# A change to a kernel

A Trainium2 kernel in raw Bass. Each change is traced through the code before it is run; then its result is given, and at the end why.

## The inputs

From the reference program:

~~~python
D_MODEL = 1024
BATCH = 1
SEQ = 256
DEPTH = 1
DEC_BATCH = 1
DEC_SEQ = 64
PAST_LEN = 512
CHUNK = 64
N_META = 16
Q_BLOCK = 128
M_HEADS = 4
M_DK = D_MODEL // M_HEADS
M_DV = D_MODEL // M_HEADS
M_QK = M_HEADS * M_DK
M_V = M_HEADS * M_DV
CONV_W = 4
A_HEADS = 8
NOPE_DIM = 128
ROPE_DIM = 64
V_HEAD = 128
Q_LORA = 3 * D_MODEL // 8
KV_LORA = D_MODEL // 4
ROPE_THETA = 10000.0
ATTN_SCALE = (NOPE_DIM + ROPE_DIM) ** -0.5
N_EXPERTS = 32
TOP_K = 4
D_FF = D_MODEL
SWIGLU_LIMIT = 7.0
SWIGLU_ALPHA = 1.702
MOE_BLOCK = 128
EPS = 1e-6
IN_SIZES = (2 * M_QK, M_V, M_V, M_HEADS, M_HEADS, Q_LORA, KV_LORA, ROPE_DIM, D_MODEL, D_MODEL)
IN_SPLITS = tuple(int(s) for s in np.cumsum(IN_SIZES)[:-1])
D_IN = int(sum(IN_SIZES))
kernel_name = 'hybrid_mlstm_mla_moe_stream_step'
~~~

The reference program's inputs, by name, type and shape:

~~~text
x_prompt: float32 [1, 256, 1024]
x_sample: float32 [1, 64, 1024]
cache_kv_latent: float32 [1, 1, 512, 256]
cache_k_rope: float32 [1, 1, 512, 64]
state_mlstm_C: float32 [1, 1, 4, 256, 256]
state_mlstm_n: float32 [1, 1, 4, 256]
state_mlstm_m: float32 [1, 1, 4]
state_conv: float32 [1, 1, 3, 2048]
meta_tokens: float32 [16, 1024]
g_mix_norm: float32 [1, 1024]
w_in: float32 [1, 1024, 6856]
b_if: float32 [1, 8]
w_conv: float32 [1, 4, 2048]
b_conv: float32 [1, 2048]
g_mh_norm: float32 [1, 1024]
w_proj_a: float32 [1, 1024, 1024]
g_q_norm: float32 [1, 384]
g_kv_norm: float32 [1, 256]
w_uq: float32 [1, 384, 1536]
w_uk: float32 [1, 256, 8, 128]
w_uv: float32 [1, 256, 8, 128]
w_proj_b: float32 [1, 1024, 1024]
w_out: float32 [1, 1024, 1024]
g_ffn_norm: float32 [1, 1024]
w_router: float32 [1, 1024, 32]
b_router: float32 [1, 32]
w_gate_up: float32 [1, 32, 1024, 2048]
b_gate_up: float32 [1, 32, 2048]
w_down: float32 [1, 32, 1024, 1024]
b_down: float32 [1, 32, 1024]
g_final_norm: float32 [1024]
~~~

## The kernel

This version passes the check below. Parts that the changes do not touch are left out, as marked.

~~~python
import concourse.bass as bass
import numpy as np
from concourse import mybir
from contextlib import ExitStack
F32 = mybir.dt.float32
I32 = mybir.dt.int32
U32 = mybir.dt.uint32
ALU = mybir.AluOpType
ACT = mybir.ActivationFunctionType
AX = mybir.AxisListType
D = 1024
KD = D // 128
TS, TM, TX = 64, 16, 256
TP = TM + TX
NT = TS + TP
PAST = 512
ROWS = [(0, 128), (128, 128), (256, NT - 256)]
CHUNKS = [(0, 64), (64, 16)] + [(80 + 64 * c, 64) for c in range(4)]
KEYS = [(64, 128), (192, 128), (320, 16), (0, 64)]
MH, AH = 4, 8
NOPE, ROPE, KVL, QL = 128, 64, 256, 384
NE, TOPK, BLK = 32, 4, 64
MAXB = NE + NT * TOPK // BLK
NB1 = MAXB + 2
SCALE = float(np.float32((NOPE + ROPE) ** -0.5))
EPS = 1e-6
LIMIT, ALPHA = 7.0, 1.702
NEG = -1e30
CONST_AT = {}
# ... lines 30 to 34 left out
CONST_N = _at
def constants():
    c = np.zeros((128, CONST_N), np.float32)
    def put(name, a):
        o, n = CONST_AT[name]
        c[:a.shape[0], o:o + n] = a
    put("ident", np.eye(128))
    put("ones", np.ones((128, 128)))
    put("below", np.triu(np.ones((128, 128)), 1))
    half = ROPE // 2
    pos = np.concatenate([TM + PAST + np.arange(TS), np.arange(TP)]).astype(np.float32)
    freq = np.float32(10000.0) ** (-np.arange(half, dtype=np.float32) / np.float32(half))
    ang = (pos[None, :] * freq[:, None].astype(np.float32)).astype(np.float32)
    put("cos", np.concatenate([np.cos(ang), np.cos(ang)]))
    put("sin", np.concatenate([-np.sin(ang), np.sin(ang)]))
    put("swap", np.roll(np.eye(ROPE), half, axis=0))
    mask = np.zeros((64, NT))
    for c0, n in CHUNKS:
# ... lines 53 to 58 left out
    put("expert", np.tile(np.arange(NE), (128, 1)))
    put("block", np.tile(np.arange(NB1), (128, 1)))
    put("lane", np.arange(128)[:, None] - 32 * np.arange(4)[None, :])
    return c
PANELS = (["ifq", "kv"] + [f"qk{i}" for i in range(4)] + ["v0", "v1", "o0", "o1", "uq0", "uq1", "ukuv"]
          + [f"g{i}" for i in range(4)] + ["pa0", "pa1", "pb0", "pb1", "wo0", "wo1"])
SLOT = 4096
UPSLOT, DNSLOT = [4, 5, 3, 0], [1, 2]
def by_chunk(pair, h, src):
    return [(pair[:, TS * h:TS * h + TS], src[:, 0:TS]),
            (pair[:, 2 * TS + TM * h:2 * TS + TM * h + TM], src[:, TS:TS + TM]),
            (pair[:, 2 * (TS + TM):2 * NT].rearrange("p (c h t) -> p c h t", c=4, h=2)[:, :, h, :],
             src[:, TS + TM:NT].rearrange("p (c t) -> p c t", c=4))]
def units(hp):
    return [(hp, c) for c in range(6)]
def job_list():
# ... lines 75 to 94 left out
    for hp in range(4):
# ... lines 96 to 100 left out
        for n in range(len(u) + 2):
            if n < len(u):
                j += [("sc",) + u[n] + (p,) for p in range(2 if u[n][1] == 0 else 1)]
            if n >= 2:
                j += [("ol",) + u[n - 2]]
            if 1 <= n <= len(u):
                j += [("pT",) + u[n - 1] + (p,) for p in range(2 if u[n - 1][1] == 0 else 1)]
        j += [("ov", hp, h) for h in (0, 1)]
    j += [("g", i) for i in range(16)]
# ... lines 110 to 115 left out
JOBS = job_list()
JOB = {name: n for n, name in enumerate(JOBS)}
assert len(JOB) == len(JOBS)
def qcol(col):
    return col if col < TS else col + 3
def build(nc, i, o, x_rows_dram, y_rows_dram):
    with ExitStack() as ctx:
        def sb(name, shape, dt=F32):
            return ctx.enter_context(nc.sbuf_tensor(name, shape, dt))
        def sem(name):
            return ctx.enter_context(nc.semaphore(name))
# ... lines 127 to 152 left out
        def cst(name, rows=128):
            at, n = CONST_AT[name]
            return const[0:rows, at:at + n]
        def r3(ap, a):
            return ap.rearrange("p (a b) -> p a b", a=a)
# ... lines 158 to 176 left out
        R_IG, R_LF, R_B, R_A, R_MX, R_WI, R_DN, R_WK = (rows4[:, n, :] for n in range(8))
# ... lines 178 to 184 left out
        C = r3(r_c[:, 0:2056], 8)
# ... lines 186 to 208 left out
        def small(n, rows=128):
            a = tab_at[0]
            tab_at[0] += n
            assert tab_at[0] <= 16 * (NT + 3)
            return r_qk[0:rows, a:a + n]
# ... lines 214 to 229 left out
        be = small(NB1)
        bei = small(NB1)
        nbi = small(2)
        firsti = small(NE)
        pick = r3(small(4 * BLK), 4)
        xg = r3(r_kv[:, 0:512], 8)
        hidT = r3(r_kv[:, 512:1024], 4)
        gt = r_kv[:, 1024:1536]
        up = r_kv[:, 2048:2560]
        sg = r_o[:, 0:512]
        gateT = r_o[0:NE, 1024:1024 + NT]
        hid = r_v[:, 0:512]
        xrow = r_v[0:BLK, 1216:2240]
        yrow = r_xt[:, 1280:1792]
        def up_w(k):
            at = UPSLOT[k // 2] * SLOT + 2 * D * (k % 2)
            return ring[:, at:at + 2 * D]
        def dn_w(j):
            at = DNSLOT[j // 2] * SLOT + 2 * D * (j % 2)
            return ring[:, at:at + 2 * D].rearrange("p (h f) -> p h f", h=2)
        V_GMIX, V_BCONV, V_WCONV, V_GMH, V_GQ, V_GKV, V_N0 = 0, 8, 24, 88, 96, 99, 101
        NVEC = 109
        banks = [ctx.enter_context(nc.psum_tensor(f"bank{b}", [128, 512], F32)) for b in range(8)]
        bank_full = [sem(f"bank_full{b}") for b in range(8)]
        bank_free = [sem(f"bank_free{b}") for b in range(8)]
        def bank(name):
            return banks[JOB[name] % 8]
        def filled(eng, *name):
            n = JOB[name]
            eng.wait_ge(bank_full[n % 8], n // 8 + 1)
        def taken(eng, *name):
            n = JOB[name]
            eng.wait_ge(bank_free[n % 8], n // 8 + 1)
# ... lines 263 to 265 left out
        slot_in = [sem(f"slot_in{n}") for n in range(4)]
        up_in = [sem(f"up_in{n}") for n in range(8)]
        dn_in = [sem(f"dn_in{n}") for n in range(4)]
        (rms_v, rms_s, xn_ready, cq_ready, kv_ready, kr_ready, low_v, low_s, conv_done, sig_ready, qk_ready,
         tail_done, pad_set, ones_set, n_set, lg_d, lg_a, gates_x, gates4, wprev_ready, e_ready, q_scaled, hs_v, hs_s,
# ... lines 271 to 276 left out
        m_glu, gates_set = sem("m_glu"), sem("gates_set")
        (m_xrow, m_gath, m_xg, m_gt, m_sig, m_hid, m_yrow, m_gate, m_up, m_down, m_store, m_dve, m_pick, m_turn, m_hidT,
         fin_v, fin_ss, fin_s, fin_out, all_out) = map(sem, (
             "m_xrow", "m_gath", "m_xg", "m_gt", "m_sig", "m_hid", "m_yrow", "m_gate", "m_up", "m_down", "m_store",
             "m_dve", "m_pick", "m_turn", "m_hidT", "fin_v", "fin_ss", "fin_s", "fin_out", "all_out"))
        m_rows_in, m_read = sem("m_rows_in"), sem("m_read")
        desti_set, blocks_out, x_sent = sem("desti_set"), sem("blocks_out"), sem("x_sent")
        yrow_free, zero_set, rows_zeroed = sem("yrow_free"), sem("zero_set"), sem("rows_zeroed")
        fin_y = [sem(f"fin_y{t}") for t in range(3)]
        dve_step, act_step = sem("dve_step"), sem("act_step")
        def pslot(p, n):
            return ring[:, (p % 4) * SLOT:(p % 4) * SLOT + n]
# ... lines 289 to 300 left out
        for p, name in enumerate(PANELS):
# ... lines 302 to 309 left out
            elif name[:2] == "uq":
                PV[name] = r3(pslot(p, 3 * 768), 3)
                c = int(name[2])
                loads[name] = [(PV[name], i["w_uq"][0].rearrange("(k p) c -> p k c", p=128)[
                    :, :, 768 * c:768 * c + 768])]
            else:
                v = pslot(p, 4096)
                PV["uk"], PV["uv"] = r3(v[:, 0:2048], 2), r3(v[:, 2048:4096], 2)
# ... lines 318 to 331 left out
        def panel_here(eng, name):
            eng.wait_ge(slot_in[PANELS.index(name) % 4], need[name])
# ... lines 334 to 337 left out
        def _(sp):
# ... lines 339 to 359 left out
            sp.dma_start(b_if[:, :], i["b_if"].rearrange("a (j h) -> h (a j)", h=4),
                         allow_slow_non_contiguous=True).then_inc(ld_mem, 16)
            sp.dma_start(mst[:, 0:1], i["state_mlstm_m"].rearrange("a b h -> h (a b)"),
                         allow_slow_non_contiguous=True).then_inc(ld_mem, 16)
            sp.dma_start(C[:, :, 0:256], i["state_mlstm_C"][0, 0].rearrange("h (b p) e -> p (h b) e", p=128)
                         ).then_inc(ld_mem, 16)
# ... lines 366 to 382 left out
            sp.dma_start(x1[0:80, 2, :], i["x_prompt"][0, 176:256, :]).then_inc(ld_x1, 16)
            sp.dma_start(up_w(0), gu[:, 0, 0, :]).then_inc(up_in[0], 16)
            sp.dma_start(up_w(1), gu[:, 0, 1, :]).then_inc(up_in[1], 16)
            sp.dma_start(up_w(2), gu[:, 0, 2, :]).then_inc(up_in[2], 16)
            sp.dma_start(up_w(3), gu[:, 0, 3, :]).then_inc(up_in[3], 16)
            filled(sp, "yb", 7)
            sp.dma_start(g_ffn_b, i["g_ffn_norm"].broadcast_to([128, D])).then_inc(ld_late, 16)
            sp.dma_start(up_w(4), gu[:, 0, 4, :]).then_inc(up_in[4], 16)
            sp.dma_start(up_w(5), gu[:, 0, 5, :]).then_inc(up_in[5], 16)
            sp.dma_start(up_w(6), gu[:, 0, 6, :]).then_inc(up_in[6], 16)
            sp.dma_start(up_w(7), gu[:, 0, 7, :]).then_inc(up_in[7], 16)
            sp.wait_ge(stored, 16 * 14)
            sp.dma_start(bd_rows, i["b_down"][0]).then_inc(ld_late, 16)
# ... lines 396 to 400 left out
            for j in range(4):
                sp.dma_start(dn_w(j), dn[:, 0, :, j, :]).then_inc(dn_in[j], 16)
            sp.wait_ge(moe_tab, 1)
            with sp.Fori(1, NE) as e:
                before = sp.value_load(firsti[0:1, bass.ds(e, 1)].bitcast(I32), min_val=0, max_val=MAXB)
                for k in range(8):
                    sp.wait_ge(m_up, before * 7 + min(k, 6) + 1)
                    sp.dma_start(up_w(k), gu[:, bass.ds(e, 1), k, :].rearrange("p a f -> p (a f)")
                                 ).then_inc(up_in[k], 16)
                for j in range(4):
                    sp.wait_ge(m_down, before * 4 + j + 1)
                    sp.dma_start(dn_w(j), dn[:, bass.ds(e, 1), :, j, :].rearrange("p a h f -> p (a h) f")
                                 ).then_inc(dn_in[j], 16)
        @block.tensor
        def _(pe):
            def begin(*name):
                n = JOB[name]
                if n >= 8:
                    pe.wait_ge(bank_free[n % 8], n // 8)
                return banks[n % 8]
            def end(ins, *name):
                ins.then_inc(bank_full[JOB[name] % 8], 1)
            def group(out, pairs, **kw):
                for n, (l, r) in enumerate(pairs):
                    ins = pe.matmul(out, l, r, start=(n == 0), stop=(n == len(pairs) - 1), **kw)
                return ins
            def turn(out, src):
                return pe.transpose(out, src, ident[0:src.shape[0], 0:src.shape[0]])
            pe.wait_ge(ld_const, 16)
            pe.wait_ge(ld_vec, 192)
            b = begin("vecT")
            end(turn(b[:, 0:NVEC], vec_rows[0:NVEC, :]), "vecT")
            b = begin("convT")
            end(turn(b[:, 0:48], conv_rows[:, :]), "convT")
            for t, (c0, n) in enumerate(ROWS):
                pe.wait_ge(xn_ready, t + 1)
                for s in range(2):
                    b = begin("xT", t, s)
                    for k in range(4):
                        ins = turn(b[:, n * k:n * k + n], xn_rows[0:n, t, 128 * (4 * s + k):128 * (4 * s + k) + 128])
                    end(ins, "xT", t, s)
            def project(name, panel, at, m, src=xT, kk=KD):
                b = begin(*name)
                end(group(b[0:m, 0:NT], [(PV[panel][:, k, at:at + m], src[:, k, :]) for k in range(kk)]), *name)
# ... lines 445 to 463 left out
            for n in range(16):
                if n == 8:
                    pe.wait_ge(kv_ready, 2)
                    pe.wait_ge(kr_ready, 1)
                    for t, (c0, m) in enumerate(KEYS):
                        b = begin("kvrow", t)
                        turn(b[0:m, 0:128], lat[:, 0, c0:c0 + m])
                        turn(b[0:m, 128:256], lat[:, 1, c0:c0 + m])
                        end(turn(b[0:m, 256:320], krT[:, c0:c0 + m]), "kvrow", t)
                panel_here(pe, f"qk{n // 4}")
                project(("qk", n), f"qk{n // 4}", 128 * (n % 4), 128)
# ... lines 475 to 482 left out
            for c, (c0, m) in enumerate(CHUNKS):
                for q, row in enumerate((R_A, R_DN, R_WK)):
                    at = 12 * c + 4 * q
                    ins = turn(b[0:m, at:at + 4], row[:, c0:c0 + m])
            end(ins, "cols")
            for n in range(8):
# ... lines 489 to 491 left out
            b = begin("convrow")
            end(turn(b[0:96, 0:128], tail[:, :, :, :].rearrange("p a b c -> p (a b c)")), "convrow")
            for n in range(8):
                panel_here(pe, f"o{n // 4}")
# ... lines 496 to 499 left out
            def heads_turned(c):
                m = CHUNKS[c][1]
                pe.wait_ge(hn_ready, c + 1)
                b = begin("hT", c)
                for k in range(8):
                    ins = turn(b[:, 64 * k:64 * k + m],
                               num[0:m, c % 2, k // 2, 128 * (k % 2):128 * (k % 2) + 128])
                end(ins, "hT", c)
            for c, (c0, m) in enumerate(CHUNKS):
                q0 = qcol(c0)
                for s in range(2):
                    b = begin("krow", c, s)
                    for k in range(4):
                        ins = turn(b[0:m, 128 * k:128 * k + 128], qk[:, 8 + 4 * s + k, q0:q0 + m])
                    end(ins, "krow", c, s)
                for s in range(2):
                    b = begin("vrow", c, s)
                    for k in range(4):
                        ins = turn(b[0:m, 128 * k:128 * k + 128], vT[:, 4 * s + k, c0:c0 + m])
                    end(ins, "vrow", c, s)
                b = begin("s", c)
# ... lines 521 to 529 left out
                if c == 0:
                    pe.wait_ge(ones_set, 1)
                    pe.wait_ge(ld_mem, 64)
                    pe.wait_ge(n_set, 1)
                else:
                    for n in range(8):
                        taken(pe, "upd", c - 1, n)
# ... lines 537 to 547 left out
                if c in (0, 5):
                    for n in range(8):
                        taken(pe, "upd", c, n)
                    b = begin("nT", c)
                    end(turn(b[0:8, 0:128], C[:, :, 256]), "nT", c)
                if c:
                    heads_turned(c - 1)
            heads_turned(5)
            pe.wait_ge(ld_cache, 32)
            for t in range(4):
                b = begin("cacheT", t)
                turn(b[:, 0:128], cache_row[:, t, 0:128])
                turn(b[:, 128:256], cache_row[:, t, 128:256])
                end(turn(b[0:64, 256:384], cache_row[:, t, 256:320]), "cacheT", t)
            for t in range(4):
                taken(pe, "cacheT", t)
                taken(pe, "kvrow", t)
            panel_here(pe, "ukuv")
            for hp in range(4):
                b = begin("ukT", hp)
                for h in (0, 1):
                    for r in (0, 1):
                        at = 128 * (2 * hp + h)
                        ins = turn(b[:, 256 * h + 128 * r:256 * h + 128 * r + 128], PV["uk"][:, r, at:at + 128])
                end(ins, "ukT", hp)
                w = f"uq{hp // 2}"
# ... lines 574 to 591 left out
                def scores(hp, c):
                    c0, m = CHUNKS[c]
                    ql_ = [qlat[:, r, 2 * c0:2 * c0 + 2 * m] for r in (0, 1)]
                    qr_ = qr[:, 2 * c0:2 * c0 + 2 * m]
                    parts = [(cache_lat, 0, PAST, cache_kr), (lat, 0, TS, krT)] if c == 0 else \
                        [(lat, TS, c0 + m - TS, krT)]
                    for p, (kl, k0, n, kr_) in enumerate(parts):
                        b = begin("sc", hp, c, p)
                        end(group(b[0:2 * m, 0:n], [(ql_[r], kl[:, r, k0:k0 + n]) for r in (0, 1)]
                                  + [(qr_, kr_[:, k0:k0 + n])]), "sc", hp, c, p)
                def key_tiles(c):
                    if c == 0:
                        return [(0, k, 128, cache_row[:, k, :]) for k in range(4)] + [(1, 4, TS, kvrow[:, 3, :])]
                    n = sum(CHUNKS[c]) - TS
                    return [(0, k, min(128, n - 128 * k), kvrow[:, k, :]) for k in range((n + 127) // 128)]
                def turn_probs(hp, c):
                    u, m, sizes = 6 * hp + c, CHUNKS[c][1], key_tiles(c)
                    pr = prob[0:2 * m, u % 2, :]
                    pe.wait_ge(pnorm, u + 1)
                    for p in range(sizes[-1][0] + 1):
                        b = begin("pT", hp, c, p)
                        for pp, k, n, _ in sizes:
                            if pp == p:
                                ins = turn(b[0:n, 128 * (k % 4):128 * (k % 4) + 2 * m], pr[:, 128 * k:128 * k + n])
                        end(ins, "pT", hp, c, p)
                def attend(hp, c):
                    u, m, sizes = 6 * hp + c, CHUNKS[c][1], key_tiles(c)
                    pt = pT[:, u % 2, :, :]
                    for p in range(sizes[-1][0] + 1):
                        taken(pe, "pT", hp, c, p)
                    b = begin("ol", hp, c)
                    for r in (0, 1):
                        ins = group(b[:, 128 * r:128 * r + 2 * m],
                                    [(row[0:n, 128 * r:128 * r + 128], pt[0:n, k, 0:2 * m]) for _, k, n, row in sizes])
                    end(ins, "ol", hp, c)
# ... lines 627 to 642 left out
                project(("g", n), f"g{n // 4}", 128 * (n % 4), 128)
            for c in range(6):
                taken(pe, "hT", c)
            for n in range(8):
                panel_here(pe, f"pa{n // 4}")
                project(("ya", n), f"pa{n // 4}", 128 * (n % 4), 128, oT)
            for hp in range(4):
                for h in (0, 1):
                    taken(pe, "ov", hp, h)
            for n in range(8):
                panel_here(pe, f"pb{n // 4}")
                project(("yb", n), f"pb{n // 4}", 128 * (n % 4), 128, ovT)
            pe.wait_ge(mix_a, 8)
            for t, (c0, m) in enumerate(ROWS):
                for s in range(2):
                    panel_here(pe, f"wo{s}")
                    b = begin("out", t, s)
                    end(group(b[0:m, :], [(mixed[:, k, c0:c0 + m], PV[f"wo{s}"][:, k, :]) for k in range(8)]),
                        "out", t, s)
            for t, (c0, m) in enumerate(ROWS):
                pe.wait_ge(x2_ready, t + 1)
                for s in range(2):
                    b = begin("x2T", t, s)
                    for k in range(4):
                        ins = turn(b[:, m * k:m * k + m], x2[0:m, t, 128 * (4 * s + k):128 * (4 * s + k) + 128])
                    end(ins, "x2T", t, s)
            pe.wait_ge(ld_late, 64)
            for t, (c0, m) in enumerate(ROWS):
                for s in range(2):
                    taken(pe, "x2T", t, s)
                b = begin("lg", t)
                end(group(b[0:m, 0:NE], [(x2T[:, k, c0:c0 + m], w_rt[:, k, :]) for k in range(8)]), "lg", t)
            pe.wait_ge(chosen_set, 3)
            for t, (c0, m) in enumerate(ROWS):
                b = begin("pos", t)
                pairs = [(cst("ones")[0:ROWS[s][1], 0:m], chosen[0:ROWS[s][1], s, :]) for s in range(t)]
                pairs += [(cst("below")[0:m, 0:m], chosen[0:m, t, :])]
                end(group(b[0:m, 0:NE], pairs), "pos", t)
            b = begin("cnt")
            end(group(b[:, 0:NE], [(cst("ones")[0:n, :], chosen[0:n, t, :]) for t, (_, n) in enumerate(ROWS)]), "cnt")
            for t, (c0, m) in enumerate(ROWS):
                pe.wait_ge(gates_set, t + 1)
                b = begin("gT", t)
                end(turn(b[0:NE, 0:m], gmat[0:m, t, :]), "gT", t)
            for t, (c0, m) in enumerate(ROWS):
                taken(pe, "gT", t)
                for s in range(2):
                    b = begin("bd", t, s)
                    end(group(b[0:m, :], [(gateT[:, c0:c0 + m], bd_rows[:, 512 * s:512 * s + 512])]), "bd", t, s)
            xt_bank, ht_bank, gate_bank, up_bank, out_bank = (banks[n] for n in range(5))
            def tokens_turned():
                for k in range(8):
                    ins = turn(xt_bank[:, BLK * k:BLK * k + BLK], xrow[:, 128 * k:128 * k + 128])
                ins.then_inc(m_gath, 1)
            pe.wait_ge(moe_tab, 1)
            taken(pe, "cnt")
            for t in range(3):
                taken(pe, "pos", t)
                for s in range(2):
                    taken(pe, "bd", t, s)
            nb = pe.value_load(nbi[0:1, 0:1].bitcast(I32), min_val=NE, max_val=MAXB)
            pe.wait_ge(m_xrow, 16)
            tokens_turned()
            def half(bank, t):
                return bank[BLK * t:BLK * t + BLK, :]
            def bias(b):
                pe.wait_ge(m_pick, b + 1)
                for q in range(4):
                    pe.matmul(half(gate_bank if q < 2 else up_bank, q % 2), pick[:, q, :], bgu[:, :],
                              start=True, stop=False, skip_group_check=True)
            bias(0)
            with pe.Fori(0, nb) as b:
                e = pe.value_load(bei[0:1, bass.ds(b, 1)].bitcast(I32), min_val=0, max_val=NE - 1)
                pe.wait_ge(m_xg, b + 1)
                for k in range(6):
                    pe.wait_ge(up_in[k], 16 * e + 16)
                    w = up_w(k)
                    for q in range(4):
                        ins = pe.matmul(half(gate_bank if q < 2 else up_bank, q % 2), xg[:, k, :],
                                        w[:, 512 * q:512 * q + 512], start=False, stop=False, skip_group_check=True)
                    ins.then_inc(m_up, 1)
                for k in (6, 7):
                    pe.wait_ge(up_in[k], 16 * e + 16)
                for bank_, q0, done in ((gate_bank, 0, m_gate), (up_bank, 2, m_up)):
                    for k in (6, 7):
                        for t in range(2):
                            ins = pe.matmul(half(bank_, t), xg[:, k, :],
                                            up_w(k)[:, 512 * (q0 + t):512 * (q0 + t) + 512], start=False,
                                            stop=(k == 7), skip_group_check=True)
                    ins.then_inc(done, 1)
                pe.wait_ge(m_xrow, 16 * b + 32)
                pe.sem_inc(m_rows_in, 1)
                tokens_turned()
                pe.wait_ge(m_read, b + 1)
                bias(b + 1)
                pe.wait_ge(m_hid, b + 1)
                for j in range(4):
                    ins = turn(ht_bank[:, 128 * j:128 * j + 128], hid[:, 128 * j:128 * j + 128])
                ins.then_inc(m_turn, 1)
                pe.wait_ge(m_hidT, b + 1)
                pe.wait_ge(yrow_free, b + 1)
                for j in range(4):
                    pe.wait_ge(dn_in[j], 16 * e + 16)
                    w = dn_w(j)
                    for h in range(2):
                        for t in range(2):
                            ins = pe.matmul(half(out_bank, t), hidT[:, j, BLK * h:BLK * h + BLK],
                                            w[:, h, 512 * t:512 * t + 512], start=(j == 0 and h == 0),
                                            stop=(j == 3 and h == 1), skip_group_check=True)
                    ins.then_inc(m_down, 1)
        @block.scalar
        def _(act):
            steps = [0]
            def step(ins):
                steps[0] += 1
                ins.then_inc(act_step, 1)
                act.wait_ge(act_step, steps[0])
            def take(ins, *name):
                n = JOB[name]
                ins.then_inc(bank_free[n % 8], 1)
                act.wait_ge(bank_free[n % 8], n // 8 + 1)
            def signal(ins, s, v):
                ins.then_inc(s, 1)
                act.wait_ge(s, v)
            def copy(out, src, scale=1.0):
                return act.activation(out, src, ACT.Copy, scale=scale)
            act.wait_ge(ld_x, 80)
            for t, (_, n) in enumerate(ROWS):
                signal(act.activation(xn_rows[0:n, t, :], x_rows[0:n, t, :], ACT.Square, accum_out=ss[0:n, t:t + 1]),
                       rms_s, t + 1)
            for t, (_, n) in enumerate(ROWS):
                act.wait_ge(rms_v, t + 1)
                signal(act.activation(ss[0:n, t:t + 1], ss[0:n, t:t + 1], ACT.Sqrt), rms_s, 4 + t)
            filled(act, "vecT")
            take(copy(vec[:, 0:NVEC], bank(("vecT",))[:, 0:NVEC]), "vecT")
            filled(act, "convT")
            take(copy(convst[:, :, :], bank(("convT",))[:, 0:48].rearrange("p (j c) -> p j c", j=3)), "convT")
            for n in range(3):
                filled(act, "cq", n)
                signal(act.activation(sq[:, n, :], bank(("cq", n))[:, 0:NT], ACT.Square), cq_ready, n + 1)
                take(copy(cq[:, n, :], bank(("cq", n))[:, 0:NT], vec[:, V_GQ + n:V_GQ + n + 1]), "cq", n)
            for n in range(2):
                filled(act, "ckv", n)
                signal(act.activation(sq[:, 3 + n, :], bank(("ckv", n))[:, 0:NT], ACT.Square), cq_ready, n + 4)
                take(copy(lat[:, n, :], bank(("ckv", n))[:, 0:NT]), "ckv", n)
            filled(act, "kr")
            take(copy(kr_raw, bank(("kr",))[0:64, 0:NT]), "kr")
            for n, r in enumerate((rq, rk)):
                act.wait_ge(low_v, n + 1)
                signal(act.activation(r, r, ACT.Sqrt), low_s, n + 1)
            act.wait_ge(lg_d, 1)
            signal(act.activation(R_MX, R_A, ACT.Exp), lg_a, 1)
            act.wait_ge(lg_d, 2)
            signal(act.activation(R_MX, R_MX, ACT.Ln), lg_a, 2)
            act.wait_ge(gates_x, 1)
            step(act.activation(R_WI, R_WI, ACT.Exp, scale=-1.0))
            step(act.activation(R_DN, R_DN, ACT.Exp, scale=-1.0))
            signal(act.activation(R_WK, R_WK, ACT.Exp), gates4, 1)
            def sigmoid_qk(n):
                act.wait_ge(conv_done, n + 1)
                if n >= 2:
                    act.wait_ge(qk_ready, n - 1)
                signal(act.activation(sig[:, n % 2, :], qk[:, n, :], ACT.Sigmoid), sig_ready, n + 1)
            act.wait_ge(pad_set, 1)
            for n in range(16):
                if n == 8:
                    for t, (c0, m) in enumerate(KEYS):
                        filled(act, "kvrow", t)
                        take(copy(kvrow[0:m, t, :], bank(("kvrow", t))[0:m, 0:320]), "kvrow", t)
                filled(act, "qk", n)
                if n >= 2:
                    act.wait_ge(conv_done, n - 1)
                    act.wait_ge(tail_done, n - 1)
                p = bank(("qk", n))
                step(copy(u_pad[:, n % 2, 0:3], convst[:, :, n]))
                step(copy(u_pad[:, n % 2, 3:67], p[:, 0:64]))
                take(copy(u_pad[:, n % 2, 70:342], p[:, 64:NT]), "qk", n)
                if n:
                    sigmoid_qk(n - 1)
            sigmoid_qk(15)
# ... lines 823 to 838 left out
            for c, (c0, m) in enumerate(CHUNKS):
                if c:
                    taken(act, "s", c - 1)
                for h in range(4):
                    signal(act.activation(wexp[0:m, h, 0:m], emat[0:m, h, c0:c0 + m], ACT.Exp,
                                          bias=colT[0:m, c, 0, h:h + 1]), e_ready, 4 * c + h + 1)
                if c >= 2:
                    filled(act, "upd", c - 2, 7)
# ... lines 847 to 876 left out
            for hp in range(4):
                filled(act, "ukT", hp)
                take(copy(ukT[:, :, :], bank(("ukT", hp))[:, :].rearrange("p (h r) -> p h r", h=2)), "ukT", hp)
                for n in range(4):
                    filled(act, "ql", hp, n)
                    for j, (dst, src) in enumerate(by_chunk(qlat[:, n % 2, :], n // 2, bank(("ql", hp, n))[:, 0:NT])):
                        if j < 2:
                            step(copy(dst, src))
                        else:
                            take(copy(dst, src), "ql", hp, n)
                for c in range(7):
                    if c < 6:
                        u, m = 6 * hp + c, CHUNKS[c][1]
                        act.wait_ge(pmax, u + 1)
                        if u >= 2:
                            filled(act, "pT", (u - 2) // 6, (u - 2) % 6, 1 if (u - 2) % 6 == 0 else 0)
                        parts = [(0, PAST), (PAST, TS)] if c == 0 else [(0, CHUNKS[c][0] + m - TS)]
                        for p, (at, n) in enumerate(parts):
                            take(act.activation(prob[0:2 * m, u % 2, at:at + n], bank(("sc", hp, c, p))[0:2 * m, 0:n],
                                                ACT.Exp, bias=st[0:2 * m, u % 2, 3:4], scale=SCALE,
                                                accum_out=st[0:2 * m, u % 2, 4 + p:5 + p]), "sc", hp, c, p)
                    if c:
# ... lines 899 to 904 left out
                        if c == 1:
                            take(copy(pT[:, u % 2, 0:4, :], p), "pT", hp, 0, 0)
                            filled(act, "pT", hp, 0, 1)
                            take(copy(pT[0:64, u % 2, 4, :], bank(("pT", hp, 0, 1))[0:64, 0:128]), "pT", hp, 0, 1)
                        else:
                            f, rest = n // 128, n % 128
                            if f:
# ... lines 912 to 935 left out
            act.wait_ge(moe_tab, 1)
            nb = act.value_load(nbi[0:1, 0:1].bitcast(I32), min_val=NE, max_val=MAXB)
            def tokens():
                return copy(xg[:, :, :], banks[0][:, :].rearrange("p (k s) -> p k s", k=8))
            act.wait_ge(m_gath, 1)
            signal(tokens(), m_xg, 1)
            with act.Fori(0, nb) as b:
                act.wait_ge(m_gt, b + 1)
                act.activation(sg, gt, ACT.Sigmoid, scale=ALPHA).then_inc(m_sig, 1)
                act.wait_ge(m_gath, b + 2)
                tokens().then_inc(m_xg, 1)
                act.wait_ge(m_turn, b + 1)
                copy(hidT[:, :, :], banks[1][:, :].rearrange("p (j s) -> p j s", j=4)).then_inc(m_hidT, 1)
                act.wait_ge(m_down, 4 * b + 4)
                copy(yrow, banks[4][:, :]).then_inc(m_yrow, 1)
                act.wait_ge(m_yrow, b + 1)
# ... lines 952 to 960 left out
        def _(dve):
            steps = [0]
            def step(ins):
                steps[0] += 1
                ins.then_inc(dve_step, 1)
                dve.wait_ge(dve_step, steps[0])
            def take(ins, *name):
                n = JOB[name]
                ins.then_inc(bank_free[n % 8], 1)
                dve.wait_ge(bank_free[n % 8], n // 8 + 1)
            def signal(ins, s, v):
                ins.then_inc(s, 1)
                dve.wait_ge(s, v)
            def ts(out, a, s1, op0, s2=None, op1=ALU.bypass):
                return dve.tensor_scalar(out, a, s1, s2, op0, op1)
            def tt(out, a, b, op):
                return dve.tensor_tensor(out, a, b, op)
            def stt(out, a, s, b, op0, op1):
                return dve.scalar_tensor_tensor(out=out, in0=a, scalar=s, in1=b, op0=op0, op1=op1)
# ... lines 980 to 1028 left out
            for c, (c0, m) in enumerate(CHUNKS):
                s, e = slice(c0, c0 + m), slice(c0 + m - 1, c0 + m)
                step(dve.tensor_tensor_scan(R_MX[:, s], R_A[:, s], R_A[:, s], mst[:, c:c + 1], ALU.max, ALU.max))
                new = 8 if c == 0 else c + 1
                step(tt(mst[:, new:new + 1], R_B[:, e], R_MX[:, e], ALU.add))
                step(ts(R_WI[:, s], R_MX[:, s], mst[:, c:c + 1], ALU.subtract))
                step(ts(R_WK[:, s], R_A[:, s], R_MX[:, e], ALU.subtract))
            signal(tt(R_DN, R_B, R_MX, ALU.add), gates_x, 1)
            def silu(n):
                dve.wait_ge(sig_ready, n + 1)
                signal(stt(qk[:, n, :], qk[:, n, :], 1.0 if n < 8 else 1.0 / 16, sig[:, n % 2, :],
                           ALU.mult, ALU.mult), qk_ready, n + 1)
            for n in range(16):
                taken(dve, "qk", n)
                u = u_pad[:, n % 2, :]
                def w(j):
                    return vec[:, V_WCONV + 16 * j + n:V_WCONV + 16 * j + n + 1]
# ... lines 1046 to 1065 left out
            def heads_out(c):
                c0, m = CHUNKS[c]
                filled(dve, "hT", c)
                take(tt(oT[:, :, c0:c0 + m],
                        bank(("hT", c))[:, :].rearrange("p (k t) -> p k t", k=8)[:, :, 0:m],
                        oT[:, :, c0:c0 + m], ALU.mult), "hT", c)
            dve.wait_ge(wprev_ready, 4)
            for c, (c0, m) in enumerate(CHUNKS):
# ... lines 1074 to 1080 left out
                for h in range(4):
                    q = qk[:, 2 * h:2 * h + 2, q0:q0 + m]
                    ins = tt(q, q, wib[:, h:h + 1, c0:c0 + m].broadcast_to([128, 2, m]), ALU.mult)
                    if h < 3:
                        step(ins)
                    else:
                        signal(ins, q_scaled, c + 1)
                for h in range(4):
# ... lines 1089 to 1099 left out
                for n in range(8):
                    filled(dve, "upd", c, n)
                    p = bank(("upd", c, n))[:, 0:257]
                    if c == 1:
                        take(dve.tensor_copy(C[:, n, :], p), "upd", c, n)
                    else:
                        take(stt(C[:, n, :], C[:, n, :], wprev[:, n // 2, c:c + 1], p, ALU.mult, ALU.add),
                             "upd", c, n)
# ... lines 1108 to 1110 left out
                for h in range(4):
                    ins = ts(num[0:m, c % 2, h, 0:256], num[0:m, c % 2, h, 0:256], hs[0:m, 5, h:h + 1], ALU.mult)
                    if h < 3:
                        step(ins)
                    else:
                        signal(ins, hn_ready, c + 1)
                if c:
                    heads_out(c - 1)
            heads_out(5)
            for hp in range(4):
                for h in (0, 1):
# ... lines 1122 to 1128 left out
                    for j, ((dst, a), (_, b)) in enumerate(zip(by_chunk(qr, h, qx[:, h, :]), by_chunk(qr, h, qtmp))):
                        ins = tt(dst, a, b, ALU.add)
                        if j < 2:
                            step(ins)
                        else:
                            signal(ins, q_ready, 2 * hp + h + 1)
                for c in range(8):
                    if c < 6:
                        u, m = 6 * hp + c, CHUNKS[c][1]
                        s = st[0:2 * m, u % 2, :]
                        parts = [PAST, TS] if c == 0 else [CHUNKS[c][0] + m - TS]
                        for p, n in enumerate(parts):
                            filled(dve, "sc", hp, c, p)
# ... lines 1142 to 1145 left out
                    if 1 <= c <= 6:
                        u, (c0, m) = 6 * hp + c - 1, CHUNKS[c - 1]
                        n = PAST + TS if c == 1 else c0 + m - TS
                        s = st[0:2 * m, u % 2, :]
                        for p in range(2 if c == 1 else 1):
                            taken(dve, "sc", hp, c - 1, p)
                        if c == 1:
# ... lines 1153 to 1156 left out
                    if c >= 2:
# ... lines 1158 to 1160 left out
                        for r in (0, 1):
                            ins = dve.tensor_copy(olat[:, r, :, c0:c0 + m],
                                                  p[:, r, :].rearrange("p (h t) -> p h t", h=2))
                            if r:
                                take(ins, "ol", hp, c - 2)
                            else:
                                step(ins)
            for n in range(8):
# ... lines 1169 to 1207 left out
            cnt = bank(("cnt",))[:, 0:NE]
            step(ts(nblk, cnt, float(BLK), ALU.is_gt, 1.0, ALU.add))
            more = range(2 * BLK, NT, BLK)
            for n in more:
                ins = stt(nblk, cnt, float(n), nblk, ALU.is_gt, ALU.add)
                if n == more[-1]:
                    take(ins, "cnt")
                else:
                    step(ins)
            step(dve.tensor_tensor_scan(pend, cst("ones")[:, 0:NE], nblk, 0.0, ALU.mult, ALU.add))
            step(tt(start, pend, nblk, ALU.subtract))
            for t, (_, m) in enumerate(ROWS):
                step(stt(posm[0:m, t, :], start[0:m, :], float(BLK), posm[0:m, t, :], ALU.mult, ALU.add))
                for k in range(4):
                    step(dve.tensor_tensor_reduce(t32[0:m, :], onehot[0:m, t, k, :], posm[0:m, t, :], 1.0, 0.0,
# ... lines 1223 to 1228 left out
            step(ts(be, be, float(NE - 1), ALU.min))
            step(dve.tensor_copy(bei[0:1, :].bitcast(I32), be[0:1, :]))
            step(ts(start[0:1, :], start[0:1, :], 1.0, ALU.subtract, 0.0, ALU.max))
            step(dve.tensor_copy(firsti[0:1, :].bitcast(I32), start[0:1, :]))
            signal(dve.tensor_copy(nbi[0:1, 0:1].bitcast(I32), pend[0:1, NE - 1:NE]), moe_tab, 1)
            for t, (_, m) in enumerate(ROWS):
                dve.wait_ge(gate_e, t + 1)
# ... lines 1236 to 1239 left out
                for k in (1, 2, 3):
                    ins = stt(g, onehot[0:m, t, k, :], gate[0:m, t, k:k + 1], g, ALU.mult, ALU.add)
                    if k < 3:
                        step(ins)
                    else:
                        signal(ins, gates_set, t + 1)
            for t, (c0, m) in enumerate(ROWS):
# ... lines 1247 to 1253 left out
            dve.wait_ge(stored, 16 * 14)
            nb = dve.value_load(nbi[0:1, 0:1].bitcast(I32), min_val=NE, max_val=MAXB)
            dve.wait_ge(moe_tab, 1)
            lane = cst("lane").unsqueeze(2).broadcast_to([128, 4, BLK])
            signal(ts(pick[:, :, :], lane, be[:, 0:1], ALU.is_equal), m_pick, 1)
            with dve.Fori(0, nb) as b:
                dve.wait_ge(m_gate, b + 1)
                ts(gt, banks[2][:, :], LIMIT, ALU.min).then_inc(m_gt, 1)
                ts(pick[:, :, :], lane, be[:, bass.ds(dve.snap(b + 1), 1)], ALU.is_equal).then_inc(m_pick, 1)
                dve.wait_ge(m_up, 7 * b + 7)
                ts(up, banks[3][:, :], LIMIT, ALU.min, -LIMIT, ALU.max).then_inc(m_read, 1)
                dve.wait_ge(m_sig, b + 1)
# ... lines 1266 to 1268 left out
                dve.wait_ge(m_dve, b + 1)
                stt(hid, up, 1.0, gt, ALU.add, ALU.mult).then_inc(m_hid, 1)
                dve.wait_ge(m_hid, b + 1)
                dve.wait_ge(m_pick, b + 2)
                dve.wait_ge(moe_tab, 1)
                dve.nop()
            for t, (_, m) in enumerate(ROWS):
                dve.wait_ge(fin_y[t], 64)
                for k in range(4):
                    y = ring[0:m, (4 * t + k) * D:(4 * t + k + 1) * D]
                    ins = stt(x1[0:m, t, :], y, gate[0:m, t, k:k + 1], x1[0:m, t, :], ALU.mult, ALU.add)
                    if k < 3:
                        step(ins)
                    else:
                        signal(ins, fin_v, 2 * t + 1)
                r = ss[0:m, 12 + t:13 + t]
# ... lines 1285 to 1290 left out
        def _(pool):
            pool.memset(u_pad[:, :, 67:70], 0.0).then_inc(pad_set, 1)
            zero = r_c[0:BLK, 3084:3084 + D]
            pool.memset(zero, 0.0).then_inc(zero_set, 1)
            pool.wait_ge(zero_set, 1)
            pool.dma_start(y_rows_dram[NE * BLK:MAXB * BLK, :].rearrange("(b s) d -> s b d", s=BLK),
                           zero.unsqueeze(1).broadcast_to([BLK, MAXB - NE, D])).then_inc(rows_zeroed, 16)
            filled(pool, "xT", 2, 1)
            ones = vrow.rearrange("p c (h e) -> p c h e", h=4)[:, :, :, 256]
            pool.memset(ones, 1.0).then_inc(ones_set, 1)
            for n in range(16):
                b0, b1 = (MAXB + 2) * n // 16, (MAXB + 2) * (n + 1) // 16
                pool.dma_start(x_rows_dram[b0 * BLK:b1 * BLK, :].rearrange("(b s) d -> s b d", s=BLK),
                               zero.unsqueeze(1).broadcast_to([BLK, b1 - b0, D])).then_inc(rows_zeroed, 16)
                taken(pool, "qk", n)
                pool.tensor_copy(tail[:, 0, :, n], u_pad[:, n % 2, 64:67])
                pool.tensor_copy(tail[:, 1, :, n], u_pad[:, n % 2, 339:342]).then_inc(tail_done, 1)
            def store(dst, src, s=stored):
                pool.dma_start(dst, src).then_inc(s, 16)
            for t, (c0, m) in enumerate(KEYS):
                taken(pool, "kvrow", t)
                if t < 3:
                    store(o["p_lat"][0, 0, c0 - TS:c0 - TS + m, :], kvrow[0:m, t, 0:256])
                    store(o["p_kr"][0, 0, c0 - TS:c0 - TS + m, :], kvrow[0:m, t, 256:320])
                else:
                    store(o["s_lat"][0, 0], kvrow[0:m, t, 0:256])
                    store(o["s_kr"][0, 0], kvrow[0:m, t, 256:320])
# ... lines 1318 to 1321 left out
            for w, name in enumerate(("s_m", "p_m")):
                pool.dma_start(o[name][0].rearrange("b h -> h b"), mst[:, 8 - 2 * w:9 - 2 * w],
                               allow_slow_non_contiguous=True).then_inc(stored, 16)
            for c, w in ((0, "s"), (5, "p")):
                for n in range(8):
# ... lines 1327 to 1331 left out
            for t, (_, m) in enumerate(ROWS):
                pool.wait_ge(desti_set, t + 1)
                for k in range(4):
                    pool.indirect_dma_start(
                        x_rows_dram[:, :], bass.IndirectOffsetOnAxis(ap=desti[0:m, t, k:k + 1].bitcast(U32), axis=0),
                        x2[0:m, t, :], None).then_inc(x_sent, 16)
            pool.wait_ge(x_sent, 16 * 12)
            pool.dma_start(xrow, x_rows_dram[0:BLK, :]).then_inc(m_xrow, 16)
            pool.wait_ge(moe_tab, 1)
            nb = pool.value_load(nbi[0:1, 0:1].bitcast(I32), min_val=NE, max_val=MAXB)
            pool.sem_inc(yrow_free, 1)
            pool.wait_ge(m_gath, 1)
            pool.dma_start(xrow, x_rows_dram[BLK:2 * BLK, :]).then_inc(m_xrow, 16)
            with pool.Fori(0, nb) as b:
                src = x_rows_dram[bass.ds(pool.snap(b * BLK + 2 * BLK), BLK), :]
                dst = y_rows_dram[bass.ds(pool.snap(b * BLK), BLK), :]
                pool.wait_ge(m_gath, b + 2)
                pool.wait_ge(moe_tab, 1)
                pool.dma_start(xrow, src).then_inc(m_xrow, 16)
                pool.wait_ge(m_yrow, b + 1)
                pool.wait_ge(moe_tab, 1)
                for h in range(2):
                    pool.dma_start(dst[:, 512 * h:512 * h + 512], yrow[BLK * h:BLK * h + BLK, :]).then_inc(m_store, 16)
                pool.wait_ge(m_store, 32 * b + 32)
                pool.sem_inc(yrow_free, 1)
            pool.wait_ge(m_store, 32 * nb)
            pool.wait_ge(m_xrow, 16 * nb + 32)
            word = u_pad[0:1, 0, 67:68]
            pool.tensor_tensor(word, word, word, ALU.add).then_inc(blocks_out, 1)
            pool.wait_ge(blocks_out, 1)
            for t, (_, m) in enumerate(ROWS):
                for k in range(4):
                    pool.indirect_dma_start(
                        ring[0:m, (4 * t + k) * D:(4 * t + k + 1) * D], None, y_rows_dram[:, :],
                        bass.IndirectOffsetOnAxis(ap=desti[0:m, t, k:k + 1].bitcast(U32), axis=0)
                    ).then_inc(fin_y[t], 16)
            for t in range(3):
# ... lines 1369 to 1372 left out
                elif t == 1:
                    store(o["y_p"][0, 48:176, :], x1[:, 1, :])
                else:
                    store(o["y_p"][0, 176:256, :], x1[0:80, 2, :])
            pool.wait_ge(stored, 16 * 18)
            pool.wait_ge(stored_c, 32)
            pool.wait_ge(x_sent, 16 * 12)
INS = ["x_prompt", "x_sample", "cache_kv_latent", "cache_k_rope", "state_mlstm_C", "state_mlstm_n", "state_mlstm_m",
# ... lines 1381 to 1383 left out
OUTS = [("y_p", (1, TX, D)), ("y_s", (1, TS, D)), ("p_lat", (1, 1, TP, KVL)), ("p_kr", (1, 1, TP, ROPE)),
# ... lines 1385 to 1387 left out
def kernel(**inputs):
    import concourse.bacc as bacc
    from concourse.bass_utils import run_bass_kernel_spmd as run
    nc = bacc.Bacc("TRN2", target_bir_lowering=False, num_devices=1)
    arrays, i, o = {}, {}, {}
    for name in INS:
        arrays["in_" + name] = np.ascontiguousarray(inputs[name])
    arrays["in_consts"] = constants()
    for name, a in arrays.items():
        i[name[3:]] = nc.dram_tensor(name, a.shape, F32, kind="ExternalInput").ap()
    for name, shape in OUTS:
        o[name] = nc.dram_tensor("out_" + name, shape, F32, kind="ExternalOutput").ap()
    x_rows_dram = nc.dram_tensor("x_rows", ((MAXB + 2) * BLK, D), F32).ap()
    y_rows_dram = nc.dram_tensor("y_rows", (MAXB * BLK, D), F32).ap()
# ... lines 1402 to 1405 left out
~~~

## The check

Each version is built for the chip and then run in the instruction-level simulator with its race detector on. The run must end, and the outputs must be finite and agree with the reference within bounds. A version can fail by a data race, a semaphore race, a deadlock, NaN or inf, wrong values, a read of memory that it has not written, or a refusal by the build. The simulator fills memory that was never written with NaN and refuses most reads of bytes that still belong to an earlier tile.

## Change 1, to the kernel above

~~~diff
--- before.py
+++ after.py
@@ -710,17 +710,14 @@
                 for q in range(4):
                     pe.matmul(half(gate_bank if q < 2 else up_bank, q % 2), pick[:, q, :], bgu[:, :],
                               start=True, stop=False, skip_group_check=True)
-            bias(0)
-            with pe.Fori(0, nb) as b:
-                e = pe.value_load(bei[0:1, bass.ds(b, 1)].bitcast(I32), min_val=0, max_val=NE - 1)
-                pe.wait_ge(m_xg, b + 1)
-                for k in range(6):
-                    pe.wait_ge(up_in[k], 16 * e + 16)
-                    w = up_w(k)
-                    for q in range(4):
-                        ins = pe.matmul(half(gate_bank if q < 2 else up_bank, q % 2), xg[:, k, :],
-                                        w[:, 512 * q:512 * q + 512], start=False, stop=False, skip_group_check=True)
-                    ins.then_inc(m_up, 1)
+            def gate_up(k, e):
+                pe.wait_ge(up_in[k], 16 * e + 16)
+                w = up_w(k)
+                for q in range(4):
+                    ins = pe.matmul(half(gate_bank if q < 2 else up_bank, q % 2), xg[:, k, :],
+                                    w[:, 512 * q:512 * q + 512], start=False, stop=False, skip_group_check=True)
+                ins.then_inc(m_up, 1)
+            def gate_up_end(e):
                 for k in (6, 7):
                     pe.wait_ge(up_in[k], 16 * e + 16)
                 for bank_, q0, done in ((gate_bank, 0, m_gate), (up_bank, 2, m_up)):
@@ -730,26 +727,49 @@
                                             up_w(k)[:, 512 * (q0 + t):512 * (q0 + t) + 512], start=False,
                                             stop=(k == 7), skip_group_check=True)
                     ins.then_inc(done, 1)
+            def hidden_turned(b):
+                pe.wait_ge(m_hid, b + 1)
+                for j in range(4):
+                    ins = turn(ht_bank[:, 128 * j:128 * j + 128], hid[:, 128 * j:128 * j + 128])
+                ins.then_inc(m_turn, 1)
+            def down(j, e):
+                pe.wait_ge(dn_in[j], 16 * e + 16)
+                w = dn_w(j)
+                for h in range(2):
+                    for t in range(2):
+                        ins = pe.matmul(half(out_bank, t), hidT[:, j, BLK * h:BLK * h + BLK],
+                                        w[:, h, 512 * t:512 * t + 512], start=(j == 0 and h == 0),
+                                        stop=(j == 3 and h == 1), skip_group_check=True)
+                ins.then_inc(m_down, 1)
+            bias(0)
+            pe.wait_ge(m_xg, 1)
+            for k in range(6):
+                gate_up(k, 0)
+            gate_up_end(0)
+            last = pe.snap(nb - 1)
+            with pe.Fori(0, last) as b:
+                e = pe.value_load(bei[0:1, bass.ds(b, 1)].bitcast(I32), min_val=0, max_val=NE - 1)
+                e1 = pe.value_load(bei[0:1, bass.ds(pe.snap(b + 1), 1)].bitcast(I32), min_val=0, max_val=NE - 1)
                 pe.wait_ge(m_xrow, 16 * b + 32)
                 pe.sem_inc(m_rows_in, 1)
                 tokens_turned()
                 pe.wait_ge(m_read, b + 1)
                 bias(b + 1)
-                pe.wait_ge(m_hid, b + 1)
-                for j in range(4):
-                    ins = turn(ht_bank[:, 128 * j:128 * j + 128], hid[:, 128 * j:128 * j + 128])
-                ins.then_inc(m_turn, 1)
+                hidden_turned(b)
                 pe.wait_ge(m_hidT, b + 1)
                 pe.wait_ge(yrow_free, b + 1)
-                for j in range(4):
-                    pe.wait_ge(dn_in[j], 16 * e + 16)
-                    w = dn_w(j)
-                    for h in range(2):
-                        for t in range(2):
-                            ins = pe.matmul(half(out_bank, t), hidT[:, j, BLK * h:BLK * h + BLK],
-                                            w[:, h, 512 * t:512 * t + 512], start=(j == 0 and h == 0),
-                                            stop=(j == 3 and h == 1), skip_group_check=True)
-                    ins.then_inc(m_down, 1)
+                down(0, e)
+                pe.wait_ge(m_xg, b + 2)
+                for j in range(3):
+                    gate_up(2 * j, e1)
+                    gate_up(2 * j + 1, e1)
+                    down(j + 1, e)
+                gate_up_end(e1)
+            hidden_turned(last)
+            pe.wait_ge(m_hidT, nb)
+            pe.wait_ge(yrow_free, nb)
+            for j in range(4):
+                down(j, NE - 1)
         @block.scalar
         def _(act):
             steps = [0]
~~~

### Trace

1. The diff, hunk by hunk.
 - `gate_up(k, e)` and `gate_up_end(e)` become functions. They touch PSUM banks 2 and 3, `xg`, `up_w(k)`, `up_in[k]`, `m_up` and `m_gate`.
 - `hidden_turned(b)` and `down(j, e)` become functions. They touch `hid`, bank 1, `hidT`, `dn_w(j)`, bank 4, `m_hid`, `m_turn`, `dn_in[j]` and `m_down`.
 - A prologue runs `bias(0)`, a wait on `m_xg` for 1, and gate and up for block 0 with expert 0.
 - The loop shrinks from `pe.Fori(0, nb)` to `pe.Fori(0, last)` with `last = nb - 1`. A second load reads `bei[b + 1]`. The trip does tokens, bias, turn, `down(0, e)`, then gate and up of block b+1 interleaved with down 1 to 3 of block b.
 - An epilogue runs `hidden_turned(last)`, waits on `m_hidT` and `yrow_free` for `nb`, and does the last four `down`.
 - No line of the scalar, vector, gpsimd or sync programs changes.

2. Sizes. NT = 64 + 272 = 336, so MAXB = 32 + 1344 // 64 = 53 and NB1 = 55. `nb` lies in 32..53 and `last` in 31..52. The highest index read through `b + 1` is `nb - 1`, at most 52, inside the 55 entries of `bei`. `bei` is written before `moe_tab` rises and PE waits for `moe_tab`, so the new load reads written bytes. Its engine already does such a load.

3. Do the constants 0 and `NE - 1` name the right experts? `nblk` starts as `is_gt` plus 1.0, so each expert owns at least one block. Block 0 belongs to expert 0. `nb` is `pend` at NE-1, so block nb-1 belongs to expert 31. Both constants hold.

4. Could the weight ring block the earlier gate/up? Let block b be the last block of expert e and block b+1 the first of e1 = e+1. SP loads `up_w(k)` for e1 after `sp.wait_ge(m_up, before * 7 + min(k, 6) + 1)` with before = b. Gate and up of block b are already issued by PE, giving 7(b+1) in all (six from `gate_up`, one from the up part of `gate_up_end`). Ahead of it on SP lie expert e's down loads, which wait only for `m_down` of expert e-1's last block. That block is finished by trip b. So `up_in[k] >= 16 * e1 + 16` can be met without block b's down. The down loads of e1 wait for `m_down` 4b+j+1, raised within trip b. No cycle here.

5. Is any buffer overwritten too early by the interleave? Banks 2 and 3 are rewritten by `bias(b + 1)` after `pe.wait_ge(m_read, b + 1)`, which DVE raises from the read of bank 3. The bank 2 read was earlier on DVE, whose queue is strict FIFO by the Trainium skill's TensorE page, and the pair is unchanged from before. `xg` for block b+1 is written by the scalar engine after `m_gath` b+2, raised behind block b's gate/up matmuls; matmuls complete in program order. PE reads it after `pe.wait_ge(m_xg, b + 2)`. `hid` of b+1 needs `m_up` 7(b+2), which follows the turns of block b. `hidT` of b+1 needs `m_turn` b+2, after all four downs of b. Bank 4 is guarded by `yrow_free` b+1. Each closes on its own wait.

6. Now the counts at the loop ends, starting with `m_gath`. Who raises it? Only `ins.then_inc(m_gath, 1)` in `tokens_turned()`. It is called once before the loop and once per PE trip. Before the change that gave 1 + nb. Now it gives 1 + (nb - 1) = nb. The epilogue contains `hidden_turned(last)`, waits and `down`, and no `tokens_turned()`.

7. Who waits on `m_gath`? The scalar engine runs `with act.Fori(0, nb) as b:` and in each trip `act.wait_ge(m_gath, b + 2)`. Take nb = 40.
 - Trip 0 asks for 2. PE has raised 1 before its loop and raises 2 in its trip 0. Met.
 - Trip 20 asks for 22. PE trip 20 raises it. Met.
 - Trip 38 asks for 40. PE trip 38, its last, raises 40. Met.
 - Trip 39 asks for 41. PE has no trip 39. The value stays at 40.

8. Is the end of `Fori` inclusive, which would restore the count? `sp.Fori(1, NE)` indexes `firsti` of NE entries and loads expert e of 32, so the end is exclusive. The old final waits agree: Pool issues 2 + nb loads of `xrow` and asks `16 * nb + 32`. The count in step 7 stands.

9. What does the stuck scalar wait hold up? After it come `act.wait_ge(m_turn, b + 1)` and the `hidT` copy with `then_inc(m_hidT, 1)`. So `m_hidT` stops at nb - 1 = 39. PE, in the epilogue, turns `hid` and then waits `pe.wait_ge(m_hidT, nb)`, that is 40. PE's remaining work raises no `m_gath` in any case. The scalar engine waits for ever and PE waits for it.

10. Pool meets the same thing: `with pool.Fori(0, nb) as b:` has `pool.wait_ge(m_gath, b + 2)`, asking 41 in trip 39. Before that trip its `yrow_free` count is 1 + 39 = 40, so `yrow_free` does satisfy PE. But its last `xrow` load, the last `y_rows_dram` store and the final gathers are never issued, so DVE also stops at `dve.wait_ge(fin_y[t], 64)`.

11. Other end counts. DVE raises `m_pick` nb + 1 times and PE needs at most nb. DVE's last trip needs `m_gate` nb, `m_up` 7nb and `m_sig` nb. PE gives the first two (prologue plus nb-1 trips), and the scalar sigmoid stands ahead of the stuck wait. `m_rows_in` now rises nb - 1 times; no printed line waits on it. `m_xrow`: PE's last trip asks 16(nb-2)+32 = 16nb, covered by Pool's trips up to nb-3. Nothing here fails earlier.

12. Weighing. The interleaving itself holds: weights, banks and buffers are each covered by a wait. The shortened PE loop drops one `tokens_turned()` while the scalar engine and Pool still count nb trips with a wait for nb + 1. That shortage exists for each nb and each schedule, and no race or wrong value was found ahead of it. The run is expected to stop in the last block, with the scalar engine and Pool on `m_gath` and PE on `m_hidT`.

Verdict before the run: it deadlocks (chance of passing: 3 in 100).

### Result

The version deadlocked.

~~~text
DeadlockException: Deadlock detected!
simulate(): machine quiescent with 11 timeline(s) still parked — deadlock:
  The program has branches, so an instruction said to be still to come may never run.
  Core 0: PL is stuck at I-5849 (EventSemaphore, just before kernel.py:1370): m_gath (Sem182) is 39 and must be >= 40. Everything found on this core that adds to it has run; PE I-2553 (Matmult, kernel.py:428) is the last in program order.
  Core 0: ACT is stuck at I-3864 (Activation, kernel.py:788): m_gath (Sem182) is 39 and must be >= 40. Everything found on this core that adds to it has run; PE I-2553 (Matmult, kernel.py:428) is the last in program order.
  Core 0: SP is stuck at I-5949 (EventSemaphore): barrier_Pool_Activation_PE_DVE_SP_release (Sem97) is 0 and must be >= 1. PL I-5952 (EventSemaphore) would add 4, but comes 49 instructions after I-5849, where PL is stuck.
  Core 0: DVE is stuck at I-5624 (TensorScalarPtr, kernel.py:999): fin_y0 (Sem2
~~~

## Trying a fix

Steps 6 and 7 found it: here nb is 39, so `m_gath` stops at 39 while PL and ACT ask 40. The repair supplies the missing `tokens_turned()` and `m_rows_in` increment before `hidden_turned(last)`, where ACT and Pool expect them, and keeps the interleave.

~~~diff
--- before.py
+++ after.py
@@ -766,4 +766,7 @@
                     down(j + 1, e)
                 gate_up_end(e1)
+            pe.wait_ge(m_xrow, 16 * nb + 16)
+            pe.sem_inc(m_rows_in, 1)
+            tokens_turned()
             hidden_turned(last)
             pe.wait_ge(m_hidT, nb)
~~~

The last turn raises `m_gath` to nb + 1. Its `m_xrow` count of 16nb + 16 needs nb + 1 loads: two before Pool's loop and nb - 1 through trip nb - 2, so no cycle arises. Bank 0 is free after `m_xg` nb, and the last gate/up matmuls precede the extra `xg` write. A race hidden by the deadlock remains the main risk, but the printed waits make a pass likely. Chance of passing: 88 in 100.

The patched version passed the check.

The run confirms that the restored turn ends the deadlock, and the check found no race behind it; the patched version was not run on a chip. The patch cures the fault and keeps the interleave. The cause's "where ACT and Pool expect them" holds for the turn only: no printed line waits on `m_rows_in`. No run tested that increment alone, so its need is not proven.

## Why change 1 failed

The rule comes from the code: a `wait_ge` can pass only if its count is raised in full, and the waiters of `m_gath` end at `b + 2` with b = nb - 1. Before the change, one `tokens_turned()` ahead of PE's loop and one in each of its `nb` trips met that. The last of them turned block nb, which no block computes with, yet its increment was needed. A chip would hang as well; the Trainium skill's hang page lists unsatisfiable semaphore waits as a cause.

The trace in hindsight. The verdict before the run was right. Steps 6 and 7 decided it. Their example with nb = 40 has the form of the run's shortage of one. Step 11's `m_xrow` count recounts correctly: two loads before the loop plus trips 0 to nb - 3 give 16nb. The result confirms step 10 on Pool and on DVE at `fin_y`; PE's wait in step 9 lies outside the printed message. Step 11 leaves `m_rows_in` open because no printed line waits on it; the patched version restores that increment too. The patched version keeps the interleaving and passes, which agrees with steps 4 and 5 in the simulator.

To carry over. When one engine's loop is shortened by peeling a trip for software pipelining, recount every semaphore its body raised against the waits of the engines that keep the full trip count, including increments for work whose result nobody uses.
